# A change to a kernel

A Trainium2 kernel in Tile for eight cores. Each change is traced through the code before it is run; then its result is given, and at the end why.

## The inputs

From the reference program:

~~~python
D_MODEL = 2048
BATCH = 1
SEQ = 256
DEPTH = 1
CHUNK = 64
SSM_EXPAND = 2
D_INNER = SSM_EXPAND * D_MODEL
SSM_HEAD_DIM = 64
SSM_HEADS = D_INNER // SSM_HEAD_DIM
SSM_GROUPS = 8
SSM_STATE = 128
CONV_K = 4
CONV_DIM = D_INNER + 2 * SSM_GROUPS * SSM_STATE
ATT_HEAD_DIM = 64
ATT_HEADS = D_MODEL // ATT_HEAD_DIM
ATT_KV_HEADS = 8
WINDOW = 128
WINDOW_CHUNKS = WINDOW // CHUNK
REL_BUCKETS = 32
REL_MAX_DIST = 128
D_FF = 4 * D_MODEL
EPS = 1e-6
Z_OFF = 0
XBC_OFF = Z_OFF + D_INNER
DT_OFF = XBC_OFF + CONV_DIM
Q_OFF = DT_OFF + SSM_HEADS
K_OFF = Q_OFF + ATT_HEADS * ATT_HEAD_DIM
V_OFF = K_OFF + ATT_KV_HEADS * ATT_HEAD_DIM
GA_OFF = V_OFF + ATT_KV_HEADS * ATT_HEAD_DIM
GB_OFF = GA_OFF + D_MODEL
IN_COLS = GB_OFF + D_MODEL
kernel_name = 'hybrid_ssd_swa_sink_encoder'
_drawn_inputs = setup_float32
def setup_float32(seed: int = 0) -> dict:
    key = jax.random.key(0)
    ks = jax.random.split(key, 20)
    f32 = jnp.float32
    def nrm(k, shape, fan_in):
        return jax.random.normal(k, shape, f32) * (fan_in ** -0.5)
    x = jax.random.normal(ks[0], (BATCH, SEQ, D_MODEL), f32)
    rel_table = jax.random.normal(ks[1], (REL_BUCKETS, ATT_HEADS), f32) * 0.5
    norm1_w = 1.0 + 0.05 * jax.random.normal(ks[2], (DEPTH, D_MODEL), f32)
    w_in = nrm(ks[3], (DEPTH, D_MODEL, IN_COLS), D_MODEL)
    conv_w = nrm(ks[4], (DEPTH, CONV_K, CONV_DIM), CONV_K)
    conv_b = 0.02 * jax.random.normal(ks[5], (DEPTH, CONV_DIM), f32)
    dt0 = jnp.exp(jax.random.uniform(ks[6], (DEPTH, SSM_HEADS), f32,
                                     math.log(1e-3), math.log(1e-1)))
    dt_bias = dt0 + jnp.log(-jnp.expm1(-dt0))
    a_log = jnp.log(jax.random.uniform(ks[7], (DEPTH, SSM_HEADS), f32, 1.0, 16.0))
    d_skip = 1.0 + 0.05 * jax.random.normal(ks[8], (DEPTH, SSM_HEADS), f32)
    ssm_norm_w = 1.0 + 0.05 * jax.random.normal(ks[9], (DEPTH, D_INNER), f32)
    sinks = 0.5 * jax.random.normal(ks[10], (DEPTH, ATT_HEADS), f32)
    w_proj_ssm = nrm(ks[11], (DEPTH, D_INNER, D_MODEL), D_INNER)
    w_proj_attn = nrm(ks[12], (DEPTH, ATT_HEADS * ATT_HEAD_DIM, D_MODEL), ATT_HEADS * ATT_HEAD_DIM)
    w_out = nrm(ks[13], (DEPTH, D_MODEL, D_MODEL), D_MODEL)
    norm2_w = 1.0 + 0.05 * jax.random.normal(ks[14], (DEPTH, D_MODEL), f32)
    w_up = nrm(ks[15], (DEPTH, D_MODEL, D_FF), D_MODEL)
    w_down = nrm(ks[16], (DEPTH, D_FF, D_MODEL), D_FF)
    final_norm_w = 1.0 + 0.05 * jax.random.normal(ks[17], (D_MODEL,), f32)
    return {'x': x, 'rel_table': rel_table, 'norm1_w': norm1_w, 'w_in': w_in,
            'conv_w': conv_w, 'conv_b': conv_b, 'dt_bias': dt_bias, 'a_log': a_log,
            'd_skip': d_skip, 'ssm_norm_w': ssm_norm_w, 'sinks': sinks,
            'w_proj_ssm': w_proj_ssm, 'w_proj_attn': w_proj_attn, 'w_out': w_out,
            'norm2_w': norm2_w, 'w_up': w_up, 'w_down': w_down,
            'final_norm_w': final_norm_w}
def setup_float32(seed=0):
    import zlib
    import numpy as np
    out = dict(_drawn_inputs(seed))
    spreads = {}
    factors = {'conv_b': 4.045, 'd_skip': 9.565, 'sinks': 8.0}
    for name, (base, spread) in spreads.items():
        noise = np.random.default_rng([zlib.crc32(name.encode()), seed]).standard_normal(out[name].shape)
        drawn = base * np.exp(spread * noise) if base else spread * noise
        out[name] = jnp.asarray(drawn.astype(out[name].dtype))
    for name, factor in factors.items():
        out[name] = (out[name] * factor).astype(out[name].dtype)
    return out
def setup_inputs():
    return {k: jnp.asarray(v).astype(jnp.bfloat16) for k, v in setup_float32(0).items()}
~~~

## The kernel

This version passes the check below. Parts that the changes do not touch are left out, as marked.

~~~python
import math
import numpy as np
import concourse.bass as bass
from concourse import mybir
BF = mybir.dt.bfloat16
F32 = mybir.dt.float32
AF = mybir.ActivationFunctionType
OP = mybir.AluOpType
AX = mybir.AxisListType
G8 = [list(range(8))]
R8 = ("core_a", "core_b", "hbm")
EPS = 1e-6
DEPTH = 3
def input_shard_spec():
    return {
        "rel_table": (None, R8),
        "dt_bias": (None, R8),
        "a_log": (None, R8),
        "d_skip": (None, R8),
        "ssm_norm_w": (None, R8),
        "sinks": (None, R8),
        "w_proj_ssm": (None, None, R8),
# ... lines 23 to 29 left out
def _t5_bucket(rel):
    nb = 16
    ret = (rel > 0).astype(np.int32) * nb
    n = np.abs(rel)
    max_exact = nb // 2
    large = max_exact + (
        np.log(np.maximum(n, 1) / max_exact) / np.log(128 / max_exact) * (nb - max_exact)
    ).astype(np.int32)
    large = np.minimum(large, nb - 1)
    return (ret + np.where(n < max_exact, n, large)).astype(np.int32)
def kernel(tc, ins, outs):
    nc = tc.nc
    pid = nc.partition_id()
    PE, DVE, ACT, POOL, SP = nc.tensor, nc.vector, nc.scalar, nc.gpsimd, nc.sync
# ... lines 44 to 48 left out
    line_dram = nc.dram_tensor("t5_line", [4, 64, 192], BF)
    ET = mybir.EngineType
    SYNC = mybir.DependencyInfo(mybir.DependencyClass.Sync, mybir.DependencyReason.DATA)
# ... lines 52 to 55 left out
    ):
        def bank(dt=F32, n=512):
            return pp.tile([128, n], dt, name="bank", tag="bank")
        def f32t(n=256):
            return wk.tile([128, n], F32, name="f", tag="f", bufs=8)
        epst = sb.tile([128, 1], F32, name="epst")
        DVE.memset(epst[:], EPS)
        def rsqrt(out, in_, scale):
            ACT.activation(out=out, in_=in_, func=AF.Ln, scale=scale, bias=epst[:])
            ACT.activation(out=out, in_=out, func=AF.Exp, scale=-0.5)
        def gate(out, num, th):
            DVE.scalar_tensor_tensor(out=out, in0=th, scalar=1.0, in1=num, op0=OP.add, op1=OP.mult)
        queue = []
        def load(out, in_):
            i = SP.dma_start(out=out, in_=in_)
            if len(queue) > DEPTH:
                tc.add_manual_dep(i.ins, queue[-DEPTH].ins.name, SYNC, reason="weight stream depth")
            queue.append(i)
            return i
        def behind(i, j):
            tc.add_manual_dep(i.ins, j.ins.name, SYNC, reason="weights after the exchange")
        x_in = ins["x"][0].rearrange("(a p) n -> p a n", p=128)
        x_sb = sb.tile([128, 2, 2048], BF, name="x_sb", tag="x_sb")
        for a, c, eng in ((0, 0, SP), (1, 0, ACT), (0, 1, ACT), (1, 1, ACT)):
            eng.dma_start(out=x_sb[:, a, c * 1024 : (c + 1) * 1024], in_=x_in[:, a, c * 1024 : (c + 1) * 1024])
        ACT.preload_act_table_set("natural_log_exp_and_others")
        win = ins["w_in"][0].rearrange("(k p) n -> p k n", p=128)
        w_x = wp.tile([128, 2, 16, 256], BF, name="w_x", tag="w_x")
        w_bc = wp.tile([128, 2, 16, 128], BF, name="w_bc", tag="w_bc")
        w_dt = wp.tile([128, 16, 8], BF, name="w_dt", tag="w_dt")
        w_z = [wp.tile([128, 16, 256], BF, name=f"w_z{c}", tag=f"w_z{c}") for c in range(2)]
        w_q = wp.tile([128, 16, 256], BF, name="w_q", tag="w_q")
        w_kv = wp.tile([128, 16, 2, 64], BF, name="w_kv", tag="w_kv")
        w_ga = wp.tile([128, 16, 256], BF, name="w_ga", tag="w_ga")
        w_gb = wp.tile([128, 16, 256], BF, name="w_gb", tag="w_gb")
        wcols = [(w_x[:, c], 4096 + 256 * c, 512) for c in range(2)] + [(w_z[c], 256 * c, 512) for c in range(2)]
        wcols += [(w_q, 10304, 256), None, (w_ga, 13376, 256), (w_gb, 15424, 256)]
        for n, wc in enumerate(wcols):
            if n == 2:
                for c in range(2):
                    for t in range(2):
                        ks = slice(8 * c, 8 * c + 8)
                        load(w_bc[:, t, ks, :], win[:, ks, bass.ds(8192 + 1024 * t + pid * 128, 128)])
            if wc is None:
                for t in range(2):
                    load(w_kv[:, :, t, :], win[:, :, bass.ds(12352 + 512 * t + pid * 64, 64)])
                continue
            nk = 8 if n else 4
            for k in range(0, 16, nk):
                load(wc[0][:, k : k + nk, :], win[:, k : k + nk, bass.ds(wc[1] + pid * wc[2], 256)])
            if n == 0:
                load(w_dt[:], win[:, :, bass.ds(10240 + pid * 8, 8)])
        ident = sb.tile([128, 128], BF, name="ident")
        rows = sb.tile([16, 128], BF, name="rows")
        rows2 = sb.tile([6, 128], BF, name="rows2")
        crow = sb.tile([5, 6, 128], BF, name="crow")
        POOL.dma_start(out=rows[:], in_=ins["norm1_w"][0].rearrange("(r c) -> r c", c=128))
        POOL.memset(ident[:], 0.0)
        POOL.affine_select(out=ident[:], in_=ident[:], compare_op=OP.not_equal, fill=1.0, base=0, pattern=[[-1, 128]], channel_multiplier=1)
        POOL.dma_start(out=crow[0:4, 0:4, :], in_=ins["conv_w"][0, :, bass.ds(pid * 512, 512)].rearrange("t (r c) -> t r c", c=128))
        POOL.dma_start(
            out=crow[0:4, 4:6, :], in_=ins["conv_w"][0, :, 4096:6144].rearrange("t (r c) -> t r c", r=2)[:, :, bass.ds(pid * 128, 128)]
        )
        POOL.dma_start(out=crow[4:5, 0:4, :], in_=ins["conv_b"][0:1, bass.ds(pid * 512, 512)].rearrange("t (r c) -> t r c", c=128))
        POOL.dma_start(
            out=crow[4:5, 4:6, :], in_=ins["conv_b"][0:1, 4096:6144].rearrange("t (r c) -> t r c", r=2)[:, :, bass.ds(pid * 128, 128)]
        )
        POOL.dma_start(out=rows2[0:4, :], in_=ins["ssm_norm_w"][0].rearrange("(r c) -> r c", c=128))
        POOL.dma_start(out=rows2[4:6, :], in_=ins["norm2_w"][0].rearrange("(r c) -> r c", c=128))
        dtb = sb.tile([128, 8], BF, name="dtb")
        POOL.dma_start(out=dtb[:], in_=ins["dt_bias"][0:1, :].to_broadcast([128, 8]))
        alg = sb.tile([128, 8], BF, name="alg")
        POOL.dma_start(out=alg[:], in_=ins["a_log"][0:1, :].to_broadcast([128, 8]))
        tri = sb.tile([128, 384], BF, name="tri")
        POOL.memset(tri[:], 1.0)
        for o in (0, 256):
            POOL.affine_select(out=tri[:, o : o + 128], in_=tri[:, o : o + 128], compare_op=OP.is_ge, fill=0.0, base=0, pattern=[[1, 128]], channel_multiplier=-1)
        selc = sb.tile([72, 8], BF, name="selc")
        POOL.memset(selc[:], 0.0)
        for o in (0, 32, 64):
            POOL.affine_select(out=selc[:], in_=selc[:], compare_op=OP.not_equal, fill=1.0, base=-o, pattern=[[-1, 8]], channel_multiplier=1)
        dsk = sb.tile([128, 8], BF, name="dsk")
        POOL.dma_start(out=dsk[:], in_=ins["d_skip"][0:1, :].to_broadcast([128, 8]))
        snk = sb.tile([128, 4], BF, name="snk")
        POOL.dma_start(out=snk[:], in_=ins["sinks"][0:1, :].to_broadcast([128, 4]))
        onem = sb.tile([128, 128], BF, name="onem")
        POOL.memset(onem[:], 1.0 / 2048.0)
        ones1 = sb.tile([128, 1], BF, name="ones1")
        POOL.memset(ones1[:], 1.0)
        oh = sb.tile([32, 192], BF, name="oh")
        tab = sb.tile([32, 4], BF, name="tab")
        bias = sb.tile([128, 2, 2, 128], BF, name="bias")
        POOL.dma_start(out=oh[:], in_=oh_dram[:, :])
        POOL.dma_start(out=tab[:], in_=ins["rel_table"][:, :])
        POOL.memset(bias[:, :, 1, 64:128], -1e30)
        ss1 = sb.tile([128, 2, 2], F32, name="ss1")
        rs1 = sb.tile([128, 2], F32, name="rs1")
        uT = sb.tile([128, 16, 256], BF, name="uT", tag="uT")
        uS = wp.tile([128, 16, 256], BF, name="uS", tag="w_u3")
        Rb = sb.tile([128, 256], BF, name="Rb")
        prm = sb.tile([128, 22], F32, name="prm")
        cpr = sb.tile([128, 6, 6], F32, name="cpr")
        xT = sb.tile([128, 4, 256], BF, name="xT", tag="xT")
        zt_ = xT[:, 0:2, :].rearrange("p a n -> p (a n)")
        DVE.memset(zt_, 0.0)
        wu_ps = bank()
        prm_ps = bank(BF, 64)
        diag = sb.tile([128, 2, 128], BF, name="diag", tag="diag")
        n1w = lambda k: prm[:, k : k + 1]
        snw = lambda i: prm[:, 16 + i : 17 + i]
        n2w = lambda i: prm[:, 20 + i : 21 + i]
        cw = lambda t, m: cpr[:, m, t : t + 1]
        cb = lambda m: cpr[:, m, 4:5]
        tq = [bank(BF, 1024) for _ in range(4)]
        def dummy(n):
            for _ in range(n):
                PE.matmul(wu_ps[:], lhsT=zt_[:, 0:128], rhs=zt_, start=True, stop=True)
        def flip(a, c):
            for k in range(8 * c, 8 * c + 8):
                o = (k % 4) * 256 + a * 128
                PE.transpose(tq[k // 4][:, o : o + 128], x_sb[:, a, k * 128 : (k + 1) * 128], ident[:])
        def square(a, c):
            ACT.activation(out=uS[:, 0:4, :].rearrange("p k t -> p (k t)"), in_=x_sb[:, a, c * 1024 : (c + 1) * 1024], func=AF.Square, accum_out=ss1[:, a, c : c + 1])
        def lift(k):
            DVE.tensor_tensor(
                out=uT[:, k : k + 2, :],
                in0=tq[k // 4][:, (k % 4) * 256 : (k % 4) * 256 + 512].rearrange("p (k t) -> p k t", k=2),
                in1=prm[:, k : k + 2].unsqueeze(2).to_broadcast([128, 2, 256]),
                op=OP.mult,
            )
        dummy(7)
        flip(0, 0)
        PE.transpose(prm_ps[:, 0:16], rows[:], ident[0:16, 0:16])
        dummy(1)
        flip(1, 0)
# ... lines 191 to 194 left out
        dummy(2)
        DVE.tensor_copy(prm[:, 0:16], prm_ps[:, 0:16])
        for c in range(2):
            for a in range(2):
                square(a, c)
        for k in range(0, 12, 2):
            lift(k)
        xbc_ps = {}
        def xw(m, k):
            return w_x[:, m // 2, k, (m % 2) * 128 : (m % 2 + 1) * 128] if m < 4 else w_bc[:, m - 4, k, :]
        def both(ms, k0, k1):
            src = uT if ms[0] < 4 else uS
            for m in ms:
                if k0 == 0:
                    xbc_ps[m] = bank()
            for k in range(k0, k1):
                for m in ms:
                    PE.matmul(xbc_ps[m][:, 0:256], lhsT=xw(m, k), rhs=src[:, k, :], start=k == 0, stop=k == 15)
        def rescale(m):
            xr = wk.tile([128, 256], F32, name="xr", tag="xr", bufs=2)
            DVE.tensor_tensor(out=xr[:], in0=xbc_ps[m][:, 0:256], in1=Rb[:], op=OP.mult)
            xbc_ps[m] = xr
        def normed(k, eng):
            eng.tensor_tensor(out=uS[:, k : k + 2, :], in0=uT[:, k : k + 2, :], in1=Rb[:].unsqueeze(1).to_broadcast([128, 2, 256]), op=OP.mult)
        both((0, 1), 0, 12)
        DVE.reduce_sum(out=rs1[:], in_=ss1[:], axis=AX.X)
        rsqrt(rs1[:], rs1[:], 1.0 / 2048)
        lift(12)
        for a in range(2):
            DVE.tensor_scalar(out=diag[:, a, :], in0=ident[:], scalar1=rs1[:, a : a + 1], scalar2=None, op0=OP.mult)
        lift(14)
        R_ps = bank()
        PE.matmul(R_ps[:, 0:256], lhsT=tri[:, 128:256], rhs=diag[:].rearrange("p a n -> p (a n)"), start=True, stop=True)
        ACT.copy(Rb[:], R_ps[:, 0:256])
        c_ps = bank(BF, 64)
        for m in range(6):
            PE.transpose(c_ps[:, 6 * m : 6 * m + 5], crow[:, m, :], ident[0:5, 0:5])
        DVE.tensor_scalar(out=cpr[:, :, 0:5], in0=c_ps[:, 0:36].rearrange("p (m s) -> p m s", s=6)[:, :, 0:5], scalar1=0.5, scalar2=None, op0=OP.mult)
        both((0, 1), 12, 16)
        dt_ps = bank()
        for a in range(2):
            for k in range(16):
                PE.matmul(dt_ps[:, a * 8 : a * 8 + 8], lhsT=uT[:, k, a * 128 : a * 128 + 128], rhs=w_dt[:, k, :], start=k == 0, stop=k == 15)
        ea = sb.tile([128, 8], F32, name="ea")
        ACT.activation(out=ea[:], in_=alg[:], func=AF.Exp)
        crw = sb.tile([128, 256], BF, name="crw", tag="diag")
        POOL.memset(crw[:], 0.0)
        for k in range(0, 16, 2):
            normed(k, POOL)
        dtv = sb.tile([128, 2, 8], F32, name="dtv")
        sp1 = sb.tile([128, 2, 8], F32, name="sp1")
        av = sb.tile([128, 2, 8], F32, name="av")
        ahl = sb.tile([128, 2, 2, 8], BF, name="ahl")
        bc2 = lambda t: t[:].unsqueeze(1).to_broadcast([128, 2, 8])
        zs = sb.tile([128, 4, 256], F32, name="zs", tag="zs")
        qT = sb.tile([128, 4, 2, 64], BF, name="qT")
        kT = sb.tile([128, 256], BF, name="kT")
        vT = sb.tile([64, 256], BF, name="vT")
        tg = sb.tile([128, 4, 256], F32, name="tg")
        def bg_gen():
            def z_done(m):
                def f(ps):
                    zt = f32t()
                    ACT.activation(out=zt[:], in_=ps[:, 0:256], func=AF.Tanh, scale=0.5)
                    gate(zs[:, m, :], ps[:, 0:256], zt[:])
                return f
            def q_done(m):
                def f(ps):
                    ACT.activation(out=qT[:, :, m, :], in_=ps[:, 0:256].rearrange("p (c q) -> p c q", q=64), func=AF.Copy, scale=0.125)
                return f
            def kv_done(ps):
                ACT.copy(kT[0:64, :], ps[0:64, 0:256])
                ACT.copy(kT[64:128, :], ps[0:64, 0:256])
                ACT.copy(vT[:], ps[64:128, 0:256])
            def g_done(m):
                def f(ps):
                    ACT.activation(out=tg[:, m, :], in_=ps[:, 0:256], func=AF.Tanh, scale=0.5)
                return f
            tiles = [(lambda k, m=m: w_z[m // 2][:, k, (m % 2) * 128 : (m % 2 + 1) * 128], z_done(m)) for m in range(4)]
            tiles += [(lambda k, m=m: w_q[:, k, m * 128 : (m + 1) * 128], q_done(m)) for m in range(2)]
            tiles += [(lambda k: w_kv[:, k, :, :].rearrange("p a b -> p (a b)"), kv_done)]
            tiles += [(lambda k, m=m: (w_ga, w_gb)[m // 2][:, k, (m % 2) * 128 : (m % 2 + 1) * 128], g_done(m)) for m in range(4)]
            pend = None
            for w, done in tiles:
                ps = bank()
                for k in range(16):
                    PE.matmul(ps[:, 0:256], lhsT=w(k), rhs=uS[:, k, :], start=k == 0, stop=k == 15)
                    if k == 5 and pend:
                        pend[0](pend[1])
                        pend = None
                    yield
                pend = (done, ps)
            pend[0](pend[1])
        bg = bg_gen()
        cnt = [0]
        def fill(n):
            for _ in range(n):
                cnt[0] += 1
                if next(bg, "end") == "end":
                    break
        def fill_to(n):
            fill(max(0, n - cnt[0]))
        BT = sb.tile([128, 2, 256], BF, name="BT")
        acc_t, th_t = {}, {}
        def conv_a(m):
            acc_t[m] = f32t()
            ACT.activation(out=acc_t[m][:], in_=xbc_ps[m][:, 0:256], func=AF.Identity, scale=cw(3, m), bias=cb(m))
        def stt(m, s):
            acc = acc_t[m]
            DVE.scalar_tensor_tensor(out=acc[:, s:256], in0=xbc_ps[m][:, 0 : 256 - s], scalar=cw(3 - s, m), in1=acc[:, s:256], op0=OP.mult, op1=OP.add)
        def conv_t(m):
            th_t[m] = f32t()
            ACT.activation(out=th_t[m][:], in_=acc_t[m][:], func=AF.Tanh)
        def conv_fin(m):
            gate(xT[:, m, :] if m < 4 else BT[:, m - 4, :], acc_t[m][:], th_t[m][:])
        cs = sb.tile([128, 2, 8], F32, name="cs")
        dd = sb.tile([128, 8, 3, 128], BF, name="dd")
        r_t = {}
        def rrow(h):
            r_ps = r_t[h] = bank()
            PE.matmul(r_ps[:, 0:256], lhsT=selc[:, h : h + 1].to_broadcast([72, 128]), rhs=crw[0:72, :], start=True, stop=True)
        ncs = sb.tile([128, 8], F32, name="ncs")
        sg_t = {}
        def clamp(h):
            sg = sg_t[h] = f32t()
            DVE.tensor_scalar(out=sg[:, 0:128], in0=r_t[h][:, 0:128], scalar1=cs[:, 0, h : h + 1], scalar2=0.0, op0=OP.subtract, op1=OP.max)
        def decay(h):
            r_ps = r_t[h]
            sg = sg_t[h]
            ACT.activation(out=sg[:, 128:256], in_=r_ps[:, 128:256], func=AF.Relu, bias=ncs[:, h : h + 1])
            ACT.activation(out=dd[:, h, 1, :], in_=r_ps[:, 128:256], func=AF.Exp, scale=-1.0, bias=cs[:, 0, h : h + 1])
            ACT.activation(out=dd[:, h, 0:3:2, :], in_=sg[:].rearrange("p (a n) -> p a n", a=2), func=AF.Exp, scale=-1.0)
        def mmul(h):
            v = dd[:, h].rearrange("p a n -> p (a n)")
            (POOL if h in (4, 7) else DVE).tensor_tensor(out=v, in0=v, in1=cbm[:], op=OP.mult)
        rescale(0)
        conv_a(0)
        rescale(1)
        conv_a(1)
        stt(0, 1)
        for a in range(2):
            DVE.scalar_tensor_tensor(out=dtv[:, a], in0=dt_ps[:, a * 8 : a * 8 + 8], scalar=rs1[:, a : a + 1], in1=dtb[:], op0=OP.mult, op1=OP.add)
        DVE.scalar_tensor_tensor(out=sp1[:], in0=dtv[:], scalar=-1.0, in1=dtv[:], op0=OP.mult, op1=OP.min)
        ACT.activation(out=sp1[:], in_=sp1[:], func=AF.Exp)
        ACT.activation(out=sp1[:], in_=sp1[:], func=AF.Ln, bias=1.0)
        ACT.preload_act_table_set("exp_and_others")
        stt(0, 2)
        DVE.scalar_tensor_tensor(out=dtv[:], in0=dtv[:], scalar=0.0, in1=sp1[:], op0=OP.max, op1=OP.add)
        DVE.tensor_tensor(out=av[:], in0=dtv[:], in1=bc2(ea), op=OP.mult)
        stt(1, 1)
        DVE.tensor_copy(ahl[:, 0], av[:])
        DVE.tensor_tensor(out=ahl[:, 1], in0=av[:], in1=ahl[:, 0], op=OP.subtract)
        stt(0, 3)
        stt(1, 2)
        stt(1, 3)
        both((2, 3), 0, 12)
        cs_ps = bank()
        for s in range(2):
            n, tot = 0, 2 * (s + 1)
            for j in range(2):
                for k in range(s + 1):
                    PE.matmul(cs_ps[:, s * 8 : s * 8 + 8], lhsT=tri[:, 0:128] if k == s else tri[:, 128:256], rhs=ahl[:, j, k, :], start=n == 0, stop=n == tot - 1)
                    n += 1
        cr_ps = bank()
        for j in range(2):
            PE.matmul(cr_ps[0:8, 0:256], lhsT=ahl[:, j, 0, :], rhs=tri[:, 0:256], start=j == 0, stop=False)
        for j in range(2):
            PE.matmul(cr_ps[0:8, 128:256], lhsT=ahl[:, j, 1, :], rhs=tri[:, 0:128], start=False, stop=j == 1)
        conv_t(0)
        conv_t(1)
        both((2, 3), 12, 16)
        both((4, 5), 0, 3)
        r1 = f32t()
        DVE.tensor_copy(crw[0:8, :], cr_ps[0:8, 0:256])
        DVE.tensor_tensor(out=r1[0:8, :], in0=cr_ps[0:8, 0:256], in1=crw[0:8, :], op=OP.subtract)
        DVE.tensor_copy(cs[:], cs_ps[:, 0:16].rearrange("p (a h) -> p a h", a=2))
        DVE.tensor_copy(crw[32:40, :], r1[0:8, :])
        DVE.tensor_scalar(out=ncs[:], in0=cs_ps[:, 8:16], scalar1=-1.0, scalar2=None, op0=OP.mult)
        conv_fin(0)
        DVE.tensor_tensor(out=crw[64:72, :], in0=r1[0:8, :], in1=crw[32:40, :], op=OP.subtract)
        conv_fin(1)
        def slot(m, fin, hs, nxt):
            for h in hs:
                clamp(h)
            if nxt is not None:
                conv_a(nxt)
            decay(hs[0])
            stt(m, 1)
            if fin is not None:
                conv_fin(fin)
            stt(m, 2)
            stt(m, 3)
            conv_t(m)
            for h in hs[1:]:
                decay(h)
        rrow(0)
        rrow(1)
        rescale(2)
        conv_a(2)
        rescale(3)
        both((4, 5), 3, 6)
        slot(2, None, (0,), 3)
        rrow(2)
        both((4, 5), 6, 11)
        slot(3, 2, (1,), None)
        rrow(3)
        both((4, 5), 11, 16)
        clamp(2)
        decay(2)
        conv_fin(3)
        rrow(4)
        ln_ps = bank()
        PE.matmul(ln_ps[0:4, 0:192], lhsT=tab[:], rhs=oh[:], start=True, stop=True)
        n_ps = bank(BF, 64)
        PE.transpose(n_ps[:, 0:6], rows2[:], ident[0:6, 0:6])
        clamp(3)
        conv_a(4)
        decay(3)
        fill(12)
        xdt = sb.tile([128, 2, 512], BF, name="xdt")
        t_x = []
        for a in range(2):
            t_ps = bank(BF, 512)
            t_x.append(t_ps)
            for i in range(4):
                PE.transpose(t_ps[:, i * 128 : (i + 1) * 128], xT[:, i, a * 128 : a * 128 + 128], ident[:])
        def mk_xdt(a):
            DVE.tensor_tensor(
                out=xdt[:, a, :].rearrange("p (h d) -> p h d", d=64),
                in0=t_x[a][:].rearrange("p (h d) -> p h d", d=64),
                in1=dtv[:, a, :].unsqueeze(2).to_broadcast([128, 8, 64]),
                op=OP.mult,
            )
        ln_sb = sb.tile([4, 192], BF, name="ln_sb")
        DVE.tensor_copy(ln_sb[:], ln_ps[0:4, 0:192])
        DVE.tensor_scalar(out=prm[:, 16:22], in0=n_ps[:, 0:6], scalar1=0.5, scalar2=None, op0=OP.mult)
        POOL.dma_start(out=line_dram[:, :, :], in_=ln_sb[:].unsqueeze(1).to_broadcast([4, 64, 192]))
        for hh in range(2):
            src = line_dram[2 * hh, :, 0:128]
            ap = bass.AP(tensor=src.tensor, offset=src.offset + 63, ap=[[191, 64], [64 * 192, 2], [1, 128]])
            SP.dma_start(out=bias[64 * hh : 64 * hh + 64, :, 0, :], in_=ap)
        x_own = sb.tile([128, 2, 256], BF, name="x_own")
        SP.dma_start(out=x_own[:], in_=x_in[:, :, bass.ds(pid * 256, 256)])
        fnw = sb.tile([128, 256], BF, name="fnw")
        SP.dma_start(out=fnw[:], in_=ins["final_norm_w"][0:256].unsqueeze(0).to_broadcast([128, 256]))
        w_ps = wp.tile([128, 32, 256], BF, name="w_ps", tag="w_ps")
        w_pa = wp.tile([128, 16, 256], BF, name="w_pa", tag="w_pa")
        w_o = wp.tile([128, 16, 256], BF, name="w_o")
        w_u = [wp.tile([128, 16, 256], BF, name=f"w_u{c}", tag=f"w_u{c}") for c in range(4)]
        v_ = ins["w_proj_ssm"][0].rearrange("(k p) n -> p k n", p=128)
        for c in range(4):
            load(w_ps[:, 8 * c : 8 * c + 8, :], v_[:, 8 * c : 8 * c + 8, :])
        v_ = ins["w_proj_attn"][0].rearrange("(k p) n -> p k n", p=128)
        load(w_pa[:, 0:8, :], v_[:, 0:8, :])
        slot(4, None, (4,), 5)
        mk_xdt(0)
        rrow(5)
        rrow(6)
        fill(10)
        slot(5, 4, (5,), None)
        mk_xdt(1)
        rrow(7)
        fill(8)
        clamp(6)
        conv_fin(5)
        decay(6)
        clamp(7)
        decay(7)
        fill(18)
        cb_ps = bank()
        PE.matmul(cb_ps[:, 0:256], lhsT=BT[:, 0, 0:128], rhs=BT[:, 1, :], start=True, stop=True)
        PE.matmul(cb_ps[:, 256:384], lhsT=BT[:, 0, 128:256], rhs=BT[:, 1, 128:256], start=True, stop=True)
        cbm = sb.tile([128, 384], BF, name="cbm")
        DVE.tensor_tensor(out=cbm[:], in0=cb_ps[:, 0:384], in1=tri[:], op=OP.mult)
        for h in range(8):
            mmul(h)
        dskc = sb.tile([128, 4], F32, name="dskc")
        dv = dsk[:].rearrange("p (i two) -> p i two", two=2)
        DVE.tensor_copy(dskc[0:64, :], dv[0:64, :, 0])
        DVE.tensor_copy(dskc[64:128, :], dv[64:128, :, 1])
        snkc = sb.tile([128, 2], F32, name="snkc")
        DVE.tensor_copy(snkc[0:64, :], snk[0:64, 0:2])
        DVE.tensor_copy(snkc[64:128, :], snk[64:128, 2:4])
        ident2 = sb.tile([128, 128], BF, name="ident2")
        DVE.tensor_scalar(out=ident2[:], in0=ident[:], scalar1=2.0, scalar2=None, op0=OP.mult)
        identf = sb.tile([128, 128], F32, name="identf")
        DVE.tensor_copy(identf[:], ident[:])
        g2 = sb.tile([128, 4, 256], F32, name="g2")
        gsq = sb.tile([128, 4, 256], BF, name="gsq", tag="gsq")
        y_t = {}
        def ymm(i):
            y_ps = y_t[i] = bank()
            for j in range(2):
                h = 2 * i + j
                mm = dd[:, h].rearrange("p a n -> p (a n)")
                yo = y_ps[64 * j : 64 * j + 64, :]
                PE.matmul(yo[:, 0:256], lhsT=xdt[:, 0, h * 64 : h * 64 + 64], rhs=mm[:, 0:256], start=True, stop=False)
                PE.matmul(yo[:, 128:256], lhsT=xdt[:, 1, h * 64 : h * 64 + 64], rhs=mm[:, 256:384], start=False, stop=True)
        def yfin(i):
            yv = f32t()
            DVE.scalar_tensor_tensor(out=yv[:], in0=xT[:, i, :], scalar=dskc[:, i : i + 1], in1=y_t[i][:, 0:256], op0=OP.mult, op1=OP.add)
            (POOL if i in (0, 2) else DVE).tensor_tensor(out=g2[:, i, :], in0=yv[:], in1=zs[:, i, :], op=OP.mult)
        def ysq(i):
            ACT.activation(out=gsq[:, i, :], in_=g2[:, i, :], func=AF.Square)
        fill(16)
        ymm(0)
        fill(6)
        ymm(1)
        fill(8)
        ymm(2)
        fill_to(78)
        ACT.preload_act_table_set("natural_log_exp_and_others")
        for i in range(3):
            yfin(i)
        ymm(3)
        yfin(3)
        for i in range(4):
            ysq(i)
        fill(20)
        DVE.tensor_copy(bias[:, :, 1, 0:64], bias[:, :, 0, 64:128])
        ss_ps = bank()
        for i in range(4):
            PE.matmul(ss_ps[:, 0:256], lhsT=onem[:], rhs=gsq[:, i, :], start=i == 0, stop=i == 3)
        rsg = sb.tile([128, 256], F32, name="rsg")
        rsqrt(rsg[:], ss_ps[:, 0:256], 1.0)
        yT = sb.tile([128, 4, 256], BF, name="yT", tag="yT")
        for i in range(4):
            last = DVE.scalar_tensor_tensor(out=yT[:, i, :], in0=g2[:, i, :], scalar=snw(i), in1=rsg[:], op0=OP.mult, op1=OP.mult)
        behind(load(w_pa[:, 8:16, :], ins["w_proj_attn"][0].rearrange("(k p) n -> p k n", p=128)[:, 8:16, :]), last)
        v_ = ins["w_out"][0].rearrange("(k p) n -> p k n", p=128)
# ... lines 525 to 530 left out
        ysA = wp.tile([128, 8, 4, 256], BF, name="ysA", tag="w_x")
        atA = wp.tile([128, 8, 2, 256], BF, name="atA", tag="w_bc")
        with tc.collective(replica_groups=G8, shared_outs=[ysA[:], atA[:]], sems=2) as cc:
# ... lines 534 to 537 left out
            for w in range(3):
                PE.transpose(v_ps[:, w * 64 : w * 64 + 64], vT[:, w * 64 : w * 64 + 128], ident[0:64, 0:64])
            vw = sb.tile([128, 3, 64], BF, name="vw")
            win0 = [0, 0, 1, 2]
            s_ps = [bank() for _ in range(2)]
            for g in range(2):
                PE.matmul(s_ps[g][:, 0:128], lhsT=ident[:], rhs=bias[:, g, 1, :], start=True, stop=False)
                PE.matmul(
                    s_ps[g][:, 128:512], lhsT=ident[:], rhs=bias[:, g, 0, :].unsqueeze(1).to_broadcast([128, 3, 128]), start=False, stop=False
                )
            for g in range(2):
                for c in range(4):
                    o = s_ps[g][:, c * 128 : (c + 1) * 128]
                    PE.matmul(o, lhsT=qT[64 * g : 64 * g + 64, c].rearrange("p i q -> p (i q)"), rhs=kT[64 * g : 64 * g + 64, win0[c] * 64 : win0[c] * 64 + 128], start=False, stop=c == 3)
            mx = sb.tile([128, 2, 4], F32, name="mx")
            sd = sb.tile([128, 2, 4], F32, name="sd")
            den = sb.tile([128, 2, 4], F32, name="den")
            pr = sb.tile([128, 2, 4, 128], BF, name="pr")
            for g in range(2):
                DVE.reduce_max(out=mx[:, g, :], in_=s_ps[g][:].rearrange("p (a k) -> p a k", k=128), axis=AX.X)
                DVE.tensor_scalar(out=mx[:, g, :], in0=mx[:, g, :], scalar1=snkc[:, g : g + 1], scalar2=-1.0, op0=OP.max, op1=OP.mult)
                DVE.tensor_scalar(out=sd[:, g, :], in0=mx[:, g, :], scalar1=snkc[:, g : g + 1], scalar2=None, op0=OP.add)
                for c in range(4):
                    ACT.activation(out=pr[:, g, c, :], in_=s_ps[g][:, c * 128 : (c + 1) * 128], func=AF.Exp, bias=mx[:, g, c : c + 1], accum_out=den[:, g, c : c + 1])
            DVE.tensor_copy(vw[:], v_ps[:, 0:192].rearrange("p (w d) -> p w d", d=64))
            ACT.activation(out=sd[:], in_=sd[:], func=AF.Exp)
            DVE.tensor_tensor(out=den[:], in0=den[:], in1=sd[:], op=OP.add)
            DVE.reciprocal(den[:], den[:])
            for g in range(2):
                for c in range(4):
                    DVE.tensor_scalar(out=pr[:, g, c, :], in0=pr[:, g, c, :], scalar1=den[:, g, c : c + 1], scalar2=None, op0=OP.mult)
            fill(44)
            prT = sb.tile([128, 2, 4, 128], BF, name="prT")
            for g in range(2):
                t_ps = bank(BF, 512)
                for j in range(4):
                    PE.transpose(t_ps[:, j * 128 : (j + 1) * 128], pr[:, g, j, :], ident[:])
                DVE.tensor_copy(prT[:, g], t_ps[:].rearrange("p (a k) -> p a k", k=128))
            fill(8)
            o_ps = bank()
            ov = o_ps[:].rearrange("p (i t) -> p i t", i=2)
            for g in range(2):
                for c in range(4):
                    PE.matmul(ov[64 * g : 64 * g + 64, :, c * 64 : c * 64 + 64], lhsT=vw[:, win0[c], :], rhs=prT[:, g, c, :], start=True, stop=True)
            atT = sb.tile([128, 2, 256], BF, name="atT")
            DVE.tensor_copy(atT[:], ov)
            inc = cc.remote_dma_broadcast_einops(atA[:], atT[:], remote_sem=cc.sems[1], repeat="R p i t -> S p R i t")
            cc.wait_inc(cc.sems[1], inc, acquire=[atA[:]])
            fill(999)
        w_d = [wp.tile([128, 2, 2048], BF, name=f"w_d{j}", tag=t) for j, t in enumerate(("w_z0", "w_z1", "w_q", "w_ga"))]
        v_ = ins["w_down"][0].rearrange("(m p) n -> p m n", p=128)
        mT = sb.tile([128, 2, 2, 128], BF, name="mT")
        mA_t = sb.tile([128, 2, 2, 8, 128], BF, name="mA", tag="x_sb")
        hT = sb.tile([128, 2, 256], F32, name="hT", tag="gsq")
        hw = sb.tile([128, 2, 2, 128], BF, name="hw")
        hsq = sb.tile([128, 2, 256], BF, name="hsq", tag="xT")
        hA_t = sb.tile([128, 2, 2, 8, 128], BF, name="hA", tag="uT")
        aT = sb.tile([128, 2, 8, 128], BF, name="aT", tag="zs")
        def up_tiles(a, m0, m1):
            for m in range(m0, m1):
# ... lines 598 to 600 left out
                for i in range(2):
                    for r in range(8):
                        PE.matmul(o, lhsT=w_u[m // 2][:, 2 * r + i, (m % 2) * 128 : (m % 2 + 1) * 128], rhs=hA_t[:, a, i, r, :], start=i == 0 and r == 0, stop=i == 1 and r == 7)
                if m % 2 == 1:
                    rl = f32t()
# ... lines 606 to 608 left out
        stA = sb.tile([128, 8, 2], F32, name="stA")
        st = sb.tile([128, 2], F32, name="st")
        htok = sb.tile([128, 2, 256], F32, name="htok", tag="yT")
        r2 = sb.tile([128, 2], F32, name="r2")
        with tc.collective(replica_groups=G8, shared_outs=[mA_t[:, a, m] for a in range(2) for m in range(2)] + [hA_t[:, a, m] for a in range(2) for m in range(2)] + [stA[:]], sems=9) as cc:
            def gather(out, in_, sem, pat):
                inc = cc.remote_dma_broadcast_einops(out, in_, remote_sem=cc.sems[sem], repeat=pat)
                cc.wait_inc(cc.sems[sem], inc, acquire=[out])
            t1s = [f32t() for _ in range(2)]
            def ssm_proj(a):
                ts = slice(a * 128, a * 128 + 128)
                for m in range(2):
                    ps = bank()
                    for k in range(32):
                        PE.matmul(ps[:, 0:128], lhsT=w_ps[:, k, m * 128 : (m + 1) * 128], rhs=ysA[:, k // 4, k % 4, ts], start=k == 0, stop=k == 31)
                    gate(t1s[a][:, m * 128 : m * 128 + 128], ps[:, 0:128], tg[:, m, ts])
            def att_proj(a):
                ts = slice(a * 128, a * 128 + 128)
                t2 = f32t()
                for m in range(2):
                    ms = slice(m * 128, m * 128 + 128)
                    pa = bank()
                    for k in range(16):
                        PE.matmul(pa[:, 0:128], lhsT=w_pa[:, k, ms], rhs=atA[:, k // 2, k % 2, ts], start=k == 0, stop=k == 15)
                    gate(t2[:, ms], pa[:, 0:128], tg[:, 2 + m, ts])
                    DVE.tensor_tensor(out=mT[:, a, m, :], in0=t1s[a][:, ms], in1=t2[:, ms], op=OP.add)
                    gather(mA_t[:, a, m], mT[:, a, m], 2 * a + m, "R p t -> S p R t")
# ... lines 636 to 660 left out
            for o, src in rest:
                i = load(o, src)
                tc.add_manual_dep(i.ins, last.ins.name, SYNC, reason="weights after the exchange")
# ... lines 664 to 675 left out
        dS_t = sb.tile([128, 2, 8, 256], BF, name="dS", tag="x_sb")
        rA_t = wp.tile([128, 2, 2, 8, 128], BF, name="rA", tag="w_gb")
        out_v = outs[0][0].rearrange("(a p) n -> p a n", p=128)
        fin = sb.tile([128, 2, 2, 66], F32, name="fin")
        fA_t = wp.tile([128, 2, 2, 8, 66], F32, name="fA", tag="w_ps")
        ob_t = wp.tile([128, 2, 8, 256], BF, name="ob", tag="w_pa")
        POOL.memset(fin[:], 0.0)
        def wd(m, c, r0, r1):
            return w_d[m // 2][:, m % 2, :].rearrange("p (r c n) -> p r c n", r=8, c=2)[:, r0:r1, c, :]
        def evac(a, c, r0, r1, ps, eng):
            dst = dS_t[:, a, r0:r1, c * 128 : c * 128 + 128]
            v = ps[:, 0 : (r1 - r0) * 128].rearrange("p (r n) -> p r n", n=128)
            (ACT.copy if eng is ACT else DVE.tensor_copy)(dst, v)
        def down_piece(a, c, cuts):
            for r0, r1, eng in cuts:
                ps = bank()
                for m in range(8):
                    PE.matmul(ps[:, 0 : (r1 - r0) * 128], lhsT=aT[:, a, m, :], rhs=wd(m, c, r0, r1), start=m == 0, stop=m == 7)
                evac(a, c, r0, r1, ps, eng)
# ... lines 695 to 710 left out
        def scale(a):
            rs = f32t(1)
            DVE.reduce_sum(out=rs[:], in_=fA_t[:, a, :, :, 64:65].rearrange("p c r o -> p c (r o)"), axis=AX.XY)
            rsqrt(rs[:], rs[:], 1.0 / 2048)
            obv = ob_t[:, a].rearrange("p r (c n) -> p c r n", c=2)
            for r0, r1, eng in ((0, 4, DVE), (4, 6, DVE), (6, 8, ACT)):
                ob = obv[:, :, r0:r1]
                src = fA_t[:, a, :, r0:r1, 0:64].bitcast(BF)
                if eng is DVE:
                    DVE.tensor_scalar(out=ob, in0=src, scalar1=rs[:], scalar2=None, op0=OP.mult)
                else:
                    ACT.activation(out=ob, in_=src, func=AF.Copy, scale=rs[:])
        def store(a, after=None):
            for r0, r1, eng in ((0, 4, SP), (4, 8, ACT if a else SP)):
                o = eng.dma_start(out=out_v[:, a, r0 * 256 : r1 * 256], in_=ob_t[:, a, r0:r1, :].rearrange("p r n -> p (r n)"))
                if after is not None:
                    tc.add_manual_dep(o.ins, after.ins.name, SYNC, reason="output behind the last exchange")
# ... lines 728 to 732 left out
            def exchange(a, c):
                o = rA_t[:, a, c]
                inc = cc.remote_dma_broadcast_einops(o, dS_t[:, a, :, c * 128 : c * 128 + 128], remote_sem=cc.sems[2 * a + c], rearrange="R p S f -> S p R f")
                cc.wait_inc(cc.sems[2 * a + c], inc, acquire=[o])
# ... lines 737 to 763 left out
~~~

## The check

Each version is built for the chip and then run in the instruction-level simulator with its race detector on. The run must end, and the outputs must be finite and agree with the reference within bounds. A version can fail by a data race, a semaphore race, a deadlock, NaN or inf, wrong values, a read of memory that it has not written, or a refusal by the build. The simulator fills memory that was never written with NaN and refuses most reads of bytes that still belong to an earlier tile. Tile gives a tile its slot at its first write; tiles of one tag take their slots in the order in which the code first writes them, while other ready work may be reordered; a deadlock over slots is found when the kernel is built.

## Change 1, to the kernel above

~~~diff
--- before.py
+++ after.py
@@ -63,8 +63,8 @@
         def rsqrt(out, in_, scale):
             ACT.activation(out=out, in_=in_, func=AF.Ln, scale=scale, bias=epst[:])
             ACT.activation(out=out, in_=out, func=AF.Exp, scale=-0.5)
-        def gate(out, num, th):
-            DVE.scalar_tensor_tensor(out=out, in0=th, scalar=1.0, in1=num, op0=OP.add, op1=OP.mult)
+        def gate(out, num, th, eng=None):
+            (eng or DVE).scalar_tensor_tensor(out=out, in0=th, scalar=1.0, in1=num, op0=OP.add, op1=OP.mult)
         queue = []
         def load(out, in_):
             i = SP.dma_start(out=out, in_=in_)
@@ -279,12 +279,14 @@
                 ps = bank()
                 for k in range(16):
                     PE.matmul(ps[:, 0:256], lhsT=w(k), rhs=uS[:, k, :], start=k == 0, stop=k == 15)
-                    if k == 5 and pend:
+                    if k >= 5 and pend and not hold[0]:
                         pend[0](pend[1])
                         pend = None
                     yield
+                assert pend is None
                 pend = (done, ps)
             pend[0](pend[1])
+        hold = [False]
         bg = bg_gen()
         cnt = [0]
         def fill(n):
@@ -299,20 +301,23 @@
         def conv_a(m):
             acc_t[m] = f32t()
             ACT.activation(out=acc_t[m][:], in_=xbc_ps[m][:, 0:256], func=AF.Identity, scale=cw(3, m), bias=cb(m))
-        def stt(m, s):
+        def stt(m, s, eng=None):
             acc = acc_t[m]
-            DVE.scalar_tensor_tensor(out=acc[:, s:256], in0=xbc_ps[m][:, 0 : 256 - s], scalar=cw(3 - s, m), in1=acc[:, s:256], op0=OP.mult, op1=OP.add)
+            (eng or DVE).scalar_tensor_tensor(out=acc[:, s:256], in0=xbc_ps[m][:, 0 : 256 - s], scalar=cw(3 - s, m), in1=acc[:, s:256], op0=OP.mult, op1=OP.add)
         def conv_t(m):
             th_t[m] = f32t()
             ACT.activation(out=th_t[m][:], in_=acc_t[m][:], func=AF.Tanh)
-        def conv_fin(m):
-            gate(xT[:, m, :] if m < 4 else BT[:, m - 4, :], acc_t[m][:], th_t[m][:])
+        def conv_fin(m, eng=None):
+            gate(xT[:, m, :] if m < 4 else BT[:, m - 4, :], acc_t[m][:], th_t[m][:], eng)
         cs = sb.tile([128, 2, 8], F32, name="cs")
         dd = sb.tile([128, 8, 3, 128], BF, name="dd")
         r_t = {}
         def rrow(h):
-            r_ps = r_t[h] = bank()
-            PE.matmul(r_ps[:, 0:256], lhsT=selc[:, h : h + 1].to_broadcast([72, 128]), rhs=crw[0:72, :], start=True, stop=True)
+            if h % 2 == 0:
+                b = bank()
+                for j in range(2):
+                    r_t[h + j] = b[:, 256 * j : 256 * j + 256]
+            PE.matmul(r_t[h], lhsT=selc[:, h : h + 1].to_broadcast([72, 128]), rhs=crw[0:72, :], start=True, stop=True)
         ncs = sb.tile([128, 8], F32, name="ncs")
         sg_t = {}
         def clamp(h):
@@ -326,7 +331,7 @@
             ACT.activation(out=dd[:, h, 0:3:2, :], in_=sg[:].rearrange("p (a n) -> p a n", a=2), func=AF.Exp, scale=-1.0)
         def mmul(h):
             v = dd[:, h].rearrange("p a n -> p (a n)")
-            (POOL if h in (4, 7) else DVE).tensor_tensor(out=v, in0=v, in1=cbm[:], op=OP.mult)
+            (POOL if h in (3, 5) else DVE).tensor_tensor(out=v, in0=v, in1=cbm[:], op=OP.mult)
         rescale(0)
         conv_a(0)
         rescale(1)
@@ -363,61 +368,28 @@
         conv_t(0)
         conv_t(1)
         both((2, 3), 12, 16)
-        both((4, 5), 0, 3)
+        both((4, 5), 0, 5)
         r1 = f32t()
         DVE.tensor_copy(crw[0:8, :], cr_ps[0:8, 0:256])
         DVE.tensor_tensor(out=r1[0:8, :], in0=cr_ps[0:8, 0:256], in1=crw[0:8, :], op=OP.subtract)
         DVE.tensor_copy(cs[:], cs_ps[:, 0:16].rearrange("p (a h) -> p a h", a=2))
         DVE.tensor_copy(crw[32:40, :], r1[0:8, :])
         DVE.tensor_scalar(out=ncs[:], in0=cs_ps[:, 8:16], scalar1=-1.0, scalar2=None, op0=OP.mult)
+        DVE.tensor_tensor(out=crw[64:72, :], in0=r1[0:8, :], in1=crw[32:40, :], op=OP.subtract)
         conv_fin(0)
-        DVE.tensor_tensor(out=crw[64:72, :], in0=r1[0:8, :], in1=crw[32:40, :], op=OP.subtract)
         conv_fin(1)
-        def slot(m, fin, hs, nxt):
-            for h in hs:
-                clamp(h)
-            if nxt is not None:
-                conv_a(nxt)
-            decay(hs[0])
-            stt(m, 1)
-            if fin is not None:
-                conv_fin(fin)
-            stt(m, 2)
-            stt(m, 3)
-            conv_t(m)
-            for h in hs[1:]:
-                decay(h)
-        rrow(0)
-        rrow(1)
-        rescale(2)
-        conv_a(2)
-        rescale(3)
-        both((4, 5), 3, 6)
-        slot(2, None, (0,), 3)
-        rrow(2)
-        both((4, 5), 6, 11)
-        slot(3, 2, (1,), None)
-        rrow(3)
-        both((4, 5), 11, 16)
-        clamp(2)
-        decay(2)
-        conv_fin(3)
-        rrow(4)
-        ln_ps = bank()
-        PE.matmul(ln_ps[0:4, 0:192], lhsT=tab[:], rhs=oh[:], start=True, stop=True)
-        n_ps = bank(BF, 64)
-        PE.transpose(n_ps[:, 0:6], rows2[:], ident[0:6, 0:6])
-        clamp(3)
-        conv_a(4)
-        decay(3)
-        fill(12)
+        for h in range(4):
+            rrow(h)
+        both((4, 5), 5, 16)
+        n_ps = bank()
+        PE.matmul(n_ps[0:4, 0:192], lhsT=tab[:], rhs=oh[:], start=True, stop=True)
+        PE.matmul(n_ps[:, 192:198], lhsT=rows2[:], rhs=ident[0:6, 0:6], start=True, stop=True)
         xdt = sb.tile([128, 2, 512], BF, name="xdt")
-        t_x = []
-        for a in range(2):
-            t_ps = bank(BF, 512)
-            t_x.append(t_ps)
+        t_x = {}
+        def flip_x(a):
+            t_x[a] = bank(BF, 512)
             for i in range(4):
-                PE.transpose(t_ps[:, i * 128 : (i + 1) * 128], xT[:, i, a * 128 : a * 128 + 128], ident[:])
+                PE.transpose(t_x[a][:, i * 128 : (i + 1) * 128], xT[:, i, a * 128 : a * 128 + 128], ident[:])
         def mk_xdt(a):
             DVE.tensor_tensor(
                 out=xdt[:, a, :].rearrange("p (h d) -> p h d", d=64),
@@ -425,9 +397,25 @@
                 in1=dtv[:, a, :].unsqueeze(2).to_broadcast([128, 8, 64]),
                 op=OP.mult,
             )
+        rescale(2)
+        conv_a(2)
+        rescale(3)
+        conv_a(3)
+        clamp(0)
+        clamp(1)
+        for t in range(1, 4):
+            stt(2, t)
+            stt(3, t, POOL)
+        decay(0)
+        conv_t(2)
+        decay(1)
+        conv_fin(2)
+        clamp(2)
+        clamp(3)
+        conv_a(4)
         ln_sb = sb.tile([4, 192], BF, name="ln_sb")
-        DVE.tensor_copy(ln_sb[:], ln_ps[0:4, 0:192])
-        DVE.tensor_scalar(out=prm[:, 16:22], in0=n_ps[:, 0:6], scalar1=0.5, scalar2=None, op0=OP.mult)
+        DVE.tensor_copy(ln_sb[:], n_ps[0:4, 0:192])
+        DVE.tensor_scalar(out=prm[:, 16:22], in0=n_ps[:, 192:198], scalar1=0.5, scalar2=None, op0=OP.mult)
         POOL.dma_start(out=line_dram[:, :, :], in_=ln_sb[:].unsqueeze(1).to_broadcast([4, 64, 192]))
         for hh in range(2):
             src = line_dram[2 * hh, :, 0:128]
@@ -446,27 +434,51 @@
             load(w_ps[:, 8 * c : 8 * c + 8, :], v_[:, 8 * c : 8 * c + 8, :])
         v_ = ins["w_proj_attn"][0].rearrange("(k p) n -> p k n", p=128)
         load(w_pa[:, 0:8, :], v_[:, 0:8, :])
-        slot(4, None, (4,), 5)
-        mk_xdt(0)
+        conv_t(3)
+        conv_fin(3, POOL)
+        conv_a(5)
+        for t in range(1, 4):
+            stt(4, t)
+        decay(2)
+        conv_t(4)
+        for t in range(1, 4):
+            stt(5, t)
+        decay(3)
+        hold[0] = True
+        fill(18)
+        rrow(4)
         rrow(5)
+        fill(8)
+        flip_x(0)
+        conv_fin(4)
+        clamp(4)
+        conv_t(5)
+        decay(4)
+        conv_fin(5)
+        clamp(5)
+        hold[0] = False
+        fill(5)
+        hold[0] = True
+        flip_x(1)
         rrow(6)
-        fill(10)
-        slot(5, 4, (5,), None)
-        mk_xdt(1)
         rrow(7)
-        fill(8)
-        clamp(6)
-        conv_fin(5)
-        decay(6)
-        clamp(7)
-        decay(7)
-        fill(18)
+        fill(6)
         cb_ps = bank()
         PE.matmul(cb_ps[:, 0:256], lhsT=BT[:, 0, 0:128], rhs=BT[:, 1, :], start=True, stop=True)
         PE.matmul(cb_ps[:, 256:384], lhsT=BT[:, 0, 128:256], rhs=BT[:, 1, 128:256], start=True, stop=True)
+        mk_xdt(0)
         cbm = sb.tile([128, 384], BF, name="cbm")
         DVE.tensor_tensor(out=cbm[:], in0=cb_ps[:, 0:384], in1=tri[:], op=OP.mult)
-        for h in range(8):
+        decay(5)
+        clamp(6)
+        decay(6)
+        mmul(0)
+        mmul(1)
+        clamp(7)
+        decay(7)
+        mk_xdt(1)
+        hold[0] = False
+        for h in range(2, 8):
             mmul(h)
         dskc = sb.tile([128, 4], F32, name="dskc")
         dv = dsk[:].rearrange("p (i two) -> p i two", two=2)
@@ -496,7 +508,7 @@
             (POOL if i in (0, 2) else DVE).tensor_tensor(out=g2[:, i, :], in0=yv[:], in1=zs[:, i, :], op=OP.mult)
         def ysq(i):
             ACT.activation(out=gsq[:, i, :], in_=g2[:, i, :], func=AF.Square)
-        fill(16)
+        fill(11)
         ymm(0)
         fill(6)
         ymm(1)
~~~

### Trace

1. Hunks in order.
 a. `gate` gains `eng`, default DVE.
 b. `bg_gen` calls `pend` at `k >= 5` unless `hold[0]`; an assert is added; `hold` is new.
 c. `stt`, `conv_fin` gain `eng`; `rrow` puts two heads into one bank tile, `r_t[h]` becoming an AP.
 d. `mmul` moves heads 3, 5 to POOL instead of 4, 7.
 e. `both((4, 5), ...)` is split 0-5 and 5-16; the `crw[64:72]` write moves ahead of `conv_fin(0)`; `slot` is removed; `rrow(0..3)` run early; `ln_ps` and `n_ps` share one F32 bank, the rows2 transpose becoming a matmul.
 f. `flip_x`/`mk_xdt` are split; the conv steps are unrolled, m=3 on POOL ("f", "xr", xT).
 g. The tail for heads 4-7 is reordered with `hold` toggles and fills of 18, 8, 5, 6.
 h. `fill(16)` becomes `fill(11)`.

2. POOL operands. `stt(3, t, POOL)` reads `xbc_ps[3][:, 0:256-s]`. Is that PSUM? `rescale(3)` precedes it and ends with `xbc_ps[m] = xr`, an SBUF F32 tile. `acc_t[3]` is from `f32t`, and `cw` is a [128,1] column of `cpr`, all in SBUF. `conv_fin(3, POOL)` reads `acc_t[3]` and `th_t[3]` and writes `xT[:, 3, :]`, also SBUF. m=4 and m=5 were never rescaled and stay in PSUM, but `stt(4, t)`, `stt(5, t)` and both `conv_fin` calls use DVE. `mmul(3)` and `mmul(5)` on POOL use dd and cbm, SBUF. The Trainium skill's rule that GPSIMD cannot touch PSUM is kept. It does not list this fused operation for POOL or exclude it; a small build risk remains.

3. Three POOL `stt` in a row write and read the same `acc`. The Trainium skill warns that consecutive Pool instructions are no barrier between Q7 cores. Here every access starts at partition 0 and each lane reads its own partition, so each core touches only its own share. Tile also orders the read after the write. The later ACT `conv_t(3)` reads `acc_t[3]` through a tracked tile, hence with a semaphore.

4. "xr" has 2 slots: m=0, 1, 2, 3. `rescale(2)` needs xr0 released; its last reader is `stt(0, 3)`, emitted earlier. `rescale(3)` needs xr1, last read by `stt(1, 3)`. Both close.

5. `rrow` pairs. h=0 creates bank b and sets `r_t[0]=b[:,0:256]`, `r_t[1]=b[:,256:512]`: 512 F32 = 2 KiB, one bank. Both matmuls have `start=True`. Does the second destroy the first? It clears bits of the bank, not data, and neither group accumulates; columns 0-255 keep their values. Calls go 0,1,2,3, then 4,5, then 6,7, always even first, so `r_t[h]` exists. `clamp` on DVE and `decay` on ACT now read halves of one bank; could they collide? One tile covers both halves, and Tile serializes same-bank accesses by two engines within a tensor. That closes it.

6. `n_ps`: the first matmul writes partitions 0-3, columns 0-191; the second, lhsT `rows2` [6,128] and rhs `ident[0:6,0:6]`, writes [128,6] at columns 192-197. Shape: K=6, M=128, N=6, correct. The product with identity equals rows2 transposed, now in F32. Both contract from partition 0 (K=32 and K=6), so one row group, and PE writes land in issue order. The second start only clears bits. Readers `n_ps[0:4, 0:192]` and `n_ps[:, 192:198]` match. `prm[:, 16:22]` is still written before `yfin` and `snw`.

7. `crw`. rows 0-7, 32-39 and 64-71 are all written before `rrow(0)`. The write to rows 64-71 has inputs `r1[0:8]` and `crw[32:40]`, in different quadrants, so a held follower matters. Its next DVE neighbour is now `conv_fin(0)`, whose output starts in quadrant 0 while W is quadrant 2: held. Tile also guards this pair. No hang.

8. Background generator. fill(18): tile 0 k=0..15 (pend None, assert holds, pend=tile 0), tile 1 k=0,1. fill(8): k=2..9, held. `hold` False, fill(5): k=10 calls `z_done(0)`, ending at k=14; count 31. `hold` True, fill(6): k=15, assert sees pend None, pend=tile 1, tile 2 k=0..4; count 37. `hold` False, fill(11): k=5 calls `z_done(1)`, through k=15; count 48. fill(6): tile 3 k=0..5 with `z_done(2)`; 54. fill(8): 62. `fill_to(78)` adds 16: tile 3 ends, tile 4 reaches k=13, with `z_done(3)` at k=5. So all four `zs` slices are written before `yfin(0)`. The old counts 12+10+8+18+16+6+8 also give 78. Afterwards hold stays False and the assert cannot fire.

9. Slots of "f" (8). Order: acc0, acc1, th0, th1, r1, acc2, acc3, sg0, sg1, th2, sg2, sg3, acc4, th3, acc5, th4, sg4, th5, sg5, zt, sg6, sg7. By `conv_a(2)` the first five have had their last reader emitted. At `conv_a(5)`, live: sg2, sg3, acc4, acc5, since `conv_fin(3, POOL)` is already emitted. The peak is about 5 at `conv_t(2)` and `conv_t(3)`. No new first write needs a release that depends on it.

10. Banks. The `bufs` line of pp is left out; the hardware has 8. At `rrow(3)`: xbc2, xbc3, xbc4, xbc5, b01, b23, plus cs and cr, whose readers are already emitted. `n_ps` makes 7 without those two, and none of their readers needs `n_ps`. Before fill(18), `rescale(2/3)`, `decay(0..3)`, `stt(4/5)` and the `n_ps` copies have been emitted, so the set empties. Then ps0, ps1, b45, tx0; `z_done(0)` releases ps0; tx1, b67, ps2, cb: ps1, b45, tx0, tx1, b67, ps2, cb = 7 at most. ps1 is held until fill(11), but by then tx0, tx1, b45, b67 and cb all have their last readers emitted. `ymm` follows with few live. No cycle.

11. Reads against writers. `flip_x(0)` reads xT 0-3, all finished by `conv_fin(0..3)`. `cb_ps` reads BT, after `conv_fin(4)` and `conv_fin(5)`. `mmul(0)` and `mmul(1)` follow `cbm` and `decay(0/1)`. `mmul(2..7)` follow `decay(7)`. `ymm(0)` reads xdt 0 and 1, both made before. Every head gets one clamp, then one decay.

12. Both parts of `both((4, 5))` cover k=0..15 once, with `start` at k=0 and `stop` at 15. The intervening `rrow` matmuls go to other banks and leave those sums alone.

13. Nothing found fails. The riskiest new access is POOL reading `xbc_ps[3]`, closed by `xbc_ps[m] = xr`; next is the shared bank in `rrow`, closed by non-accumulating matmuls on disjoint columns of one tracked tile. Residual doubt lies in the fused operation on POOL and the unseen `bufs`. The forecast is a pass.

Verdict before the run: it passes the check (chance of passing: 85 in 100).

### Result

The version was refused by the build.

~~~text
ValueError: I-527: Engine Pool is invalid for TensorScalarPtr instruction. Must be DVE. A scalar_tensor_tensor runs only on the Vector engine (DVE), and the compiler refuses the program. Use nc.vector.scalar_tensor_tensor
~~~

## Trying a fix

I-527 refuses a `scalar_tensor_tensor` issued on Pool: the build calls it a TensorScalarPtr instruction and accepts it only on DVE. The message names no line. Change 1 gave `gate` and `stt` an `eng` argument, and two printed call lines pass POOL: `stt(3, t, POOL)`, run for t = 1, 2, 3, and `conv_fin(3, POOL)`, which reaches `gate`. That makes four refused instructions. Step 2 established that their operands are in SBUF, but this does not make the opcode legal. With the fused operation both lines must use DVE; curing only one leaves the other refused. The POOL `mmul(3)` and `mmul(5)` are plain `tensor_tensor`, as heads 4 and 7 were in the passing kernel, so they stay. Splitting the fused operation of `stt` for POOL would add temporary tiles. Dropping the argument at the two calls is smaller and keeps the new order, shared banks and hold logic.

~~~diff
--- before.py
+++ after.py
@@ -406,5 +406,5 @@
         for t in range(1, 4):
             stt(2, t)
-            stt(3, t, POOL)
+            stt(3, t)
         decay(0)
         conv_t(2)
@@ -436,5 +436,5 @@
         load(w_pa[:, 0:8, :], v_[:, 0:8, :])
         conv_t(3)
-        conv_fin(3, POOL)
+        conv_fin(3)
         conv_a(5)
         for t in range(1, 4):
~~~

With both arguments gone, every `scalar_tensor_tensor` in the printed lines runs on DVE. No tile, slot or value changes. On DVE, `conv_fin(3)` waits for ACT's `conv_t(3)`, whose input comes from earlier DVE work, so no cycle appears, and `acc_t[3]` is still released before `conv_a(5)`. The residual risk is a fault hidden by the refusal: bank pressure under the unseen `bufs`, or the shared banks of `rrow` and `n_ps`. A recount finds neither failing. Chance of passing: 88 in 100.

The patched version passed the check.

The run confirms that I-527 was the only thing the check held against this version; the patched version was not run on a chip. The patch cures the fault. It gives up the part of the change that put work for m=3 on POOL: the three `stt` and the closing `gate` run on DVE again. The `eng` arguments stay in the helpers, where no printed call now uses them.

## Why change 1 failed

The rule comes from the message: a `scalar_tensor_tensor` runs only on the Vector engine, wherever its operands lie. Before the change these lines were protected because `gate` and `stt` named DVE outright. The message does not say which of the four instructions it met; the `stt` ones are written first and take a column `cw(3 - s, m)` as scalar, so one of them is likely.

On a chip. The build refuses this version, so no program exists and nothing reaches a chip.

The trace in hindsight. Step 2 went wrong. It stood at the deciding line, `stt(3, t, POOL)`, and tested only memory: SBUF, not PSUM. It then left "a small build risk", and step 13 forecast a pass over that doubt. Legality on the engine was left open, not checked.

The printed code gave a hint. In the passing kernel every printed `scalar_tensor_tensor` is on DVE, and the printed POOL compute is `memset`, `affine_select` and `tensor_tensor`. That is a warning and not proof; the rule itself is stated by the message.

Step 9's peak of about 5 holds at `conv_t(3)`; at `conv_t(2)` a count in code order gives 4, because `decay(0)` is written before it. That does not bear on this refusal. The pass of the patched version fits steps 5, 6, 8 and 10, which judged the shared banks, the generator and the bank count sound.

To carry over. When a change passes another engine to a helper, expand the helper and check that the instruction itself exists on that engine, besides checking where its operands lie.
